# A change to a kernel

A Trainium2 kernel in Tile. Each change is traced through the code before it is run; then its result is given, and at the end why.

## The inputs

From the reference program:

~~~python
D_MODEL = 1024
BATCH = 1
SEQ = 256
DEPTH = 1
D_MIX = D_MODEL
D_POOL = D_MIX // 2
D_ATTN = D_MIX - D_POOL
POOL_WINDOWS = (2, 4, 8, 16)
N_POOL_GROUPS = len(POOL_WINDOWS)
POOL_GROUP_DIM = D_POOL // N_POOL_GROUPS
HEAD_DIM = 64
N_HEADS = D_ATTN // HEAD_DIM
DILATION_PAIRS = ((128, 1), (512, 4), (2048, 16))
Q_BLOCK = 128
D_PROJ_IN = D_POOL + 3 * D_ATTN
D_FF = 2816
N_MOD = 9
EPS = 1e-6
kernel_name = "hybrid_pool_dilated_attn_macaron_block"
_drawn_inputs = setup_inputs
def setup_inputs(seed: int = 0) -> dict:
    key = jax.random.key(seed)
    ks = jax.random.split(key, 20)
    f32 = jnp.float32
    L, D = DEPTH, D_MODEL
    def nrm(k, shape, fan_in, mult=1.0):
        return jax.random.normal(k, shape, f32) * (mult * fan_in ** -0.5)
    def gain(k, shape):
        return 1.0 + 0.05 * jax.random.normal(k, shape, f32)
    return {
        "x": jax.random.normal(ks[0], (BATCH, SEQ, D), f32),
        "c": jax.random.normal(ks[1], (BATCH, D), f32),
        "w_ada": nrm(ks[2], (L, D, N_MOD * D), D, 0.5),
        "b_ada": 0.02 * jax.random.normal(ks[3], (L, N_MOD * D), f32),
        "g_ffn1": gain(ks[4], (L, D)),
        "w1_gate": nrm(ks[5], (L, D, D_FF), D),
        "w1_up": nrm(ks[6], (L, D, D_FF), D),
        "w1_down": nrm(ks[7], (L, D_FF, D), D_FF),
        "g_mix": gain(ks[8], (L, D)),
        "w_in": nrm(ks[9], (L, D, D_PROJ_IN), D),
        "w_pool": nrm(ks[10], (L, N_POOL_GROUPS, POOL_GROUP_DIM, POOL_GROUP_DIM), POOL_GROUP_DIM),
        "pool_scale": gain(ks[11], (L, D_POOL)),
        "w_out": nrm(ks[12], (L, D_MIX, D), D_MIX),
        "g_ffn2": gain(ks[13], (L, D)),
        "w2_gate": nrm(ks[14], (L, D, D_FF), D),
        "w2_up": nrm(ks[15], (L, D, D_FF), D),
        "w2_down": nrm(ks[16], (L, D_FF, D), D_FF),
        "g_final": gain(ks[17], (D,)),
    }
def setup_inputs(seed=0):
    import zlib
    import numpy as np
    out = dict(_drawn_inputs(seed))
    spreads = {}
    factors = {'b_ada': 2.884, 'g_ffn1': 7.643, 'g_mix': 5.079, 'pool_scale': 5.448, 'g_ffn2': 7.552}
    for name, (base, spread) in spreads.items():
        noise = np.random.default_rng([zlib.crc32(name.encode()), seed]).standard_normal(out[name].shape)
        drawn = base * np.exp(spread * noise) if base else spread * noise
        out[name] = jnp.asarray(drawn.astype(out[name].dtype))
    for name, factor in factors.items():
        out[name] = (out[name] * factor).astype(out[name].dtype)
    return out
~~~

## The kernel

This version passes the check below.

~~~python
from contextlib import ExitStack, contextmanager
import numpy as np
import concourse.bass as bass
import concourse.tile as tile
from concourse import mybir
from concourse.bass import ts
from concourse.masks import make_identity
from concourse._compat import with_exitstack
F32 = mybir.dt.float32
F32R = mybir.dt.float32r
AF = mybir.ActivationFunctionType
ALU = mybir.AluOpType
P = 128
S = 256
NT = S // P
D = 1024
KD = D // P
DFF = 2816
NCH = DFF // 256
NMOD = 9
HEADS = 8
DH = 64
WINDOWS = (2, 4, 8, 16)
EPS = 1e-6
SH1, SC1, GT1, SH2, SC2, GT2, SH3, SC3, GT3 = range(NMOD)
LEAD = 4
HOLD = 4
AHEAD = 5
URGENT = 400
TURN = 3
TURN1 = 3
TURN2 = 3
AFTER1 = 3
T2 = 3
WOUT = (2, 0, 1, 3)
ADA = -60
EARLY = 0
FIRST = (0, 1, 4, 5, 2, 3)
WF1 = (1, 22)
WMIX = (0, 8)
WLEAD = (0, 4)
RAW = 4
SPIN = (4, 8, 8, 5)
PARTS = 11
PAD = 336
def lead_set(f, j):
    return (0, 1, 2, 3) if f == 1 or j < KD // 2 else (0, 1, 4, 5)
def plan():
    def pairs(m):
        return [("ada", (m * KD + 2 * i, m * KD + 2 * i + 1)) for i in range(KD // 2)]
    def both(sc, sh):
        return [("ada", (sc * KD + j, sh * KD + j)) for j in range(KD)]
    def ffn(f, first):
        units = []
        for ci in range(first, NCH):
            units += [("gu", (f, ci, 0)), ("gu", (f, ci, 1))]
            if 0 < ci < NCH - HOLD + 1:
                units.append(("down", (f, ci - 1)))
        return units + [("down", (f, ci)) for ci in range(NCH - HOLD, NCH)]
    def weave(main, extra, start, stop):
        out, done = [], 0
        for i, u in enumerate(main):
            out.append(u)
            upto = min(max(i + 1 - start, 0), stop - start) * len(extra) // (stop - start)
            out += extra[done:upto]
            done = max(done, upto)
        return out
    order = []
    first, third = both(SC1, SH1), both(SC3, SH3)
    for j in range(KD):
        if j == KD // 2:
            order += [("gu", (0, ci, 0)) for ci in (4, 5)]
        order += [first[j], ("lead", (0, j))]
    f1 = [("gu", (0, ci, 1)) for ci in (2, 3)] + [("down", (0, ci)) for ci in FIRST[:-1]]
    f1 += [u if u != ("down", (0, 5)) else ("down", (0, FIRST[-1])) for u in ffn(0, 6)]
    order += weave(f1, pairs(GT1) + both(SC2, SH2) + pairs(GT2)[:EARLY], *WF1)
    mix = [("win", (ci, h)) for ci in (1, 2, 3, 0) for h in range(2)] + [("wout", i) for i in WOUT]
    order += weave(mix, pairs(GT2)[EARLY:] + third[:KD // 2], *WMIX)
    order += weave([("lead", (1, j)) for j in range(KD)], third[KD // 2:], *WLEAD)
    f2 = ffn(1, LEAD)
    f2 = f2[:2] + [("down", (1, ci)) for ci in range(LEAD - 1)] + f2[2:]
    order += weave(f2, pairs(GT3), 8, len(f2) - 8)
    return order
def pack(inp):
    def f(name):
        return np.asarray(inp[name])
    adaT = f("w_ada")[0].T.reshape(NMOD * KD, P, D)
    gu, down = [], []
    for i in (1, 2):
        g = f(f"w{i}_gate")[0].reshape(KD, P, NCH, 256)
        u = f(f"w{i}_up")[0].reshape(KD, P, NCH, 256)
        gu.append(np.stack([g, u], axis=3))
        down.append(f(f"w{i}_down")[0].reshape(NCH, 2, P, D))
    win = f("w_in")[0].reshape(2, 4, P, 4, 512)
    wout = f("w_out")[0].reshape(4, 2, P, D)
    order = plan()
    w = np.empty((len(order), P, 2048), np.float32)
    for i, (kind, a) in enumerate(order):
        if kind == "ada":
            w[i].reshape(P, 2, D)[:] = adaT[list(a)].transpose(1, 0, 2)
        elif kind == "lead":
            w[i].reshape(P, LEAD, 2, 256)[:] = gu[a[0]][a[1], :, list(lead_set(*a))].transpose(1, 0, 2, 3)
        elif kind == "gu":
            w[i].reshape(P, 4, 2, 256)[:] = gu[a[0]][4 * a[2]:4 * a[2] + 4, :, a[1]].transpose(1, 0, 2, 3)
        elif kind == "down":
            w[i].reshape(P, 2, D)[:] = down[a[0]][a[1]].transpose(1, 0, 2)
        elif kind == "win":
            w[i].reshape(P, 4, 512)[:] = win[a[1], :, :, a[0]].transpose(1, 0, 2)
        else:
            w[i].reshape(P, 2, D)[:] = wout[a].transpose(1, 0, 2)
    vec = np.concatenate([
        f("b_ada")[0].reshape(NMOD * KD, P).T,
        f("g_ffn1")[0].reshape(KD, P).T,
        f("g_mix")[0].reshape(KD, P).T,
        f("g_ffn2")[0].reshape(KD, P).T,
        f("pool_scale")[0].reshape(4, P).T,
    ], axis=1)
    x = f("x")[0].reshape(NT, P, D).transpose(1, 0, 2).reshape(P, NT * D)
    wpool = f("w_pool")[0].transpose(1, 0, 2).reshape(P, 4 * P)
    return {
        "w": w, "vec": np.ascontiguousarray(vec), "x": np.ascontiguousarray(x),
        "c": np.ascontiguousarray(f("c")), "gf": np.ascontiguousarray(f("g_final")).reshape(1, D),
        "wpool": np.ascontiguousarray(wpool), "band": band(), "bias": bias_table(),
    }
def band():
    t = np.arange(S)
    out = np.zeros((P, 4, 2 * P + 16), np.float32)
    for g, win in enumerate(WINDOWS):
        cnt = np.minimum(t + 1, win).astype(np.float64)
        d = t[None, :] - t[:, None]
        b = np.where((d >= 0) & (d < win), 1.0 / cnt[None, :], 0.0) - (d == 0)
        out[:, g, :P + 16] = b[:P, :P + 16]
        out[:, g, P + 16:] = b[P:, P:]
    return out
def bias_table():
    d = P + np.arange(P)[:, None] - np.arange(S)[None, :]
    cnt = (d <= 128).astype(int) + (d % 4 == 0) + (d % 16 == 0)
    ok = (d >= 0) & (cnt > 0)
    out = np.empty((P, HEADS, S), np.float32)
    for h in range(HEADS):
        slope = 2.0 ** -(8.0 * (h + 1) / HEADS)
        out[:, h] = np.where(ok, slope * d - np.log(np.maximum(cnt, 1)), 1e30)
    return out.reshape(P, HEADS * S)
@with_exitstack
def block_kernel(ctx, tc, w, vec, x, c, gf, wpool, bandd, biasd, out):
    nc = tc.nc
    order = plan()
    const = ctx.enter_context(tc.tile_pool(name="const", bufs=1))
    tiny = ctx.enter_context(tc.tile_pool(name="tiny", bufs=2))
    lay = ctx.enter_context(tc.tile_pool(name="lay", bufs=1))
    rawp = ctx.enter_context(tc.tile_pool(name="rawp", bufs=RAW))
    hip = ctx.enter_context(tc.tile_pool(name="hip", bufs=PARTS))
    lop = ctx.enter_context(tc.tile_pool(name="lop", bufs=PARTS))
    npool = ctx.enter_context(tc.tile_pool(name="npool", bufs=3))
    work = ctx.enter_context(tc.tile_pool(name="work", bufs=2))
    dram = ctx.enter_context(tc.tile_pool(name="dram", bufs=1, space=bass.MemoryType.DRAM))
    accp = ctx.enter_context(tc.tile_pool(name="accp", bufs=4, space=bass.MemoryType.PSUM))
    psp = ctx.enter_context(tc.tile_pool(name="psp", bufs=4, space=bass.MemoryType.PSUM))
    mm = nc.tensor.matmul
    urgent = lambda: tc.high_priority(offset=URGENT)
    ffn1_pool = tc.tile_pool(name="ffn1", bufs=1, reuse_waits="tile")
    fp = [ffn1_pool.__enter__()]
    h = const.tile([P, NT * D], F32, name="h")
    cb = const.tile([P, D], F32, name="cb")
    ident = const.tile([P, P], F32, name="ident")
    lay.tile([P, PAD // 4], F32, name="lay")
    crow = work.tile([P, D], F32, name="crow", tag="gt", bufs=1)[0:1, :]
    vecs = const.tile([P, vec.shape[1]], F32, name="vecs")
    nc.sync.dma_start(h[:, 0:D], x[:, 0:D])
    nc.scalar.dma_start(crow, c)
    nc.sync.dma_start(h[:, D:2 * D], x[:, D:2 * D])
    nc.scalar.dma_start(vecs, vec)
    G1, PS = NMOD * KD, NMOD * KD + 3 * KD
    mod = const.tile([P, NMOD * KD], F32, name="mod")
    acol = const.tile([P, 3 * KD], F32, name="acol")
    make_identity(nc, ident)
    gains = const.tile([P, 3 * KD], F32, name="gains")
    mhalf = const.tile([P, 1], F32, name="mhalf")
    nc.gpsimd.memset(mhalf, -0.5)
    deps = const.tile([P, 1], F32, name="deps")
    nc.gpsimd.memset(deps, D * EPS)
    ones = work.tile([KD, P], F32, name="ones", tag="gs", bufs=1)[0:1, :]
    nc.vector.memset(ones, 1.0)
    pos = [0]
    ready = {}
    bulk = []
    queues = {}
    done_mod = set()
    place = {u: i for i, u in enumerate(order)}
    def order_dep(late, early, reason):
        tc.add_manual_dep(late, early.name, mybir.DependencyInfo(
            mybir.DependencyClass.NoSync, mybir.DependencyReason.DATA), reason=reason)
    @contextmanager
    def in_order():
        traced = nc.cur_bb.bb.instructions
        done, last = len(traced), {}
        yield last
        for i in traced[done:]:
            if i.engine in last:
                order_dep(i, last[i.engine], "in order")
            last[i.engine] = i
    def behind(cast, unit, kind):
        units, first = queues.get(cast.ins.engine, ((1e9, 1e9), None))
        if unit >= units[kind]:
            order_dep(cast.ins, first, "casts later")
    def casts_after(firsts, units):
        for f in firsts:
            queues[f.engine] = (units, f)
        for cast in bulk:
            if any(cast[0].ins.engine == f.engine for f in firsts):
                behind(*cast)
    def note(cast, unit, kind):
        bulk.append((cast, unit, kind))
        behind(cast, unit, kind)
    def fetch():
        i = pos[0]
        pos[0] += 1
        kind, a = order[i]
        raw = rawp.tile([P, 2048], F32, name=f"raw{i}", tag="raw")
        nc.sync.dma_start(raw, w[i])
        if kind == "ada":
            with tc.high_priority(offset=ADA if i >= 2 * KD else 0):
                for s, m in enumerate(a):
                    r = raw[:, ts(s, D)]
                    note(nc.vector.tensor_tensor_reduce(
                        r, r, cb, 1.0, vecs[:, m:m + 1], ALU.mult, ALU.add, mod[:, m:m + 1]), i, 1)
                    done_mod.add(m)
            return
        his, los = [], []
        for s in range(2):
            hi = hip.tile([P, 1024], F32R, name=f"hi{i}_{s}", tag="hi")
            lo = lop.tile([P, 1024], F32R, name=f"lo{i}_{s}", tag="lo")
            n = 1024 // (2 if i in (1, 2 * KD - 1) else 1)
            for o in range(0, 1024, n):
                src = raw[:, s * 1024 + o:s * 1024 + o + n]
                note(nc.scalar.copy(hi[:, o:o + n], src), i + s / 2, 0)
                note(nc.vector.tensor_tensor(lo[:, o:o + n], src, hi[:, o:o + n].bitcast(F32), ALU.subtract), i + s / 2, 0)
            his.append(hi)
            los.append(lo)
        ready[(kind, a)] = (his, los)
    def cols(halves, i):
        return halves[i // 2][:, ts(i % 2, 512)]
    def want(kind, a):
        i = place[(kind, a)]
        n = sum(1 for k, _ in order[i + 1:pos[0]] if k != "ada") if pos[0] > i else -1
        while pos[0] < len(order) and n < AHEAD:
            n += order[pos[0]][0] != "ada"
            fetch()
        return ready[(kind, a)]
    def split(hi_ap, lo_ap, src):
        nc.scalar.copy(hi_ap, src)
        nc.vector.tensor_tensor(lo_ap, src, hi_ap.bitcast(F32), ALU.subtract)
    def turn(src, name):
        pt = psp.tile([P, 4, P], F32, name=name, tag="ps")
        for i in range(4):
            nc.tensor.transpose(pt[:, i, :], src[:, ts(i, P)], ident)
        return pt
    def new_n(tag):
        return (npool.tile([P, KD, P], F32R, name=f"nh{tag}", tag="nh"),
                npool.tile([P, KD, P], F32R, name=f"nl{tag}", tag="nl"))
    def norm_rows(t, tag, accs, g, units):
        ss = None
        for b in range(2):
            tmp = work.tile([P, 512], F32, name=f"res{tag}{b}", tag="t2", bufs=T2)
            nc.vector.tensor_tensor(tmp, accs[b], g[:, ts(b, 512)], ALU.mult)
            hs = h[:, t * D + b * 512:t * D + b * 512 + 512]
            nc.vector.tensor_tensor(hs, hs, tmp, ALU.add)
            v = tiny.tile([P, 1], F32, name=f"v{tag}{b}", tag="v")
            nc.vector.tensor_tensor_reduce(tmp, hs, hs, 1.0, D * EPS if ss is None else ss, ALU.mult, ALU.add, v)
            ss = v
        r = tiny.tile([P, 1], F32, name=f"r{tag}", tag="r")
        nc.gpsimd.tensor_tensor(r, ss, mhalf, ALU.pow)
        xs = [work.tile([P, 512], F32, name=f"xs{tag}{b}", tag="t2", bufs=T2) for b in range(2)]
        rows = [nc.scalar.activation(xs[0], h[:, t * D:t * D + 512], AF.Copy, scale=r),
                nc.vector.tensor_scalar(xs[1], h[:, t * D + 512:t * D + D], r, None, ALU.mult)]
        casts_after([i.ins for i in rows], units)
        return xs
    def norm_mod(xs, which, shm, tag, t=None, xT=None):
        nh, nl = new_n(tag)
        with urgent(), in_order():
            for b in range(2):
                pt = turn(xs[b], f"xt{tag}{b}")
                if xT is not None and b == 1:
                    nc.scalar.copy(xT[:, :, ts(t, P)], pt)
                    continue
                n32 = work.tile([P, 4, P], F32, name=f"n32{tag}{b}", tag="t2", bufs=T2)
                for i in range(4):
                    j = 4 * b + i
                    a, s = acol[:, which * KD + j:which * KD + j + 1], mod[:, shm * KD + j:shm * KD + j + 1]
                    nc.scalar.activation(nh[:, j, :], pt[:, i, :], AF.Identity, bias=s, scale=a)
                    nc.scalar.activation(n32[:, i, :], pt[:, i, :], AF.Identity, bias=s, scale=a)
                    if i % 2:
                        nc.vector.tensor_tensor(nl[:, j - 1:j + 1, :], n32[:, i - 1:i + 1, :],
                                                nh[:, j - 1:j + 1, :].bitcast(F32), ALU.subtract)
        return nh, nl
    def scale_cols(which, scm, lo=0, hi=KD):
        assert all(m * KD + j in done_mod for j in range(lo, hi) for m in (scm, scm - 1))
        nc.vector.scalar_tensor_tensor(
            acol[:, which * KD + lo:which * KD + hi], mod[:, scm * KD + lo:scm * KD + hi], 1.0,
            gains[:, which * KD + lo:which * KD + hi], ALU.add, ALU.mult)
    def gate_rows(gtm, factor):
        assert all(gtm * KD + j in done_mod for j in range(KD))
        pt = psp.tile([KD, P], F32, name=f"gp{gtm}", tag="ps")
        nc.tensor.transpose(pt, mod[:, ts(gtm, KD)], ident)
        sb = work.tile([KD, P], F32, name=f"gs{gtm}", tag="gs", bufs=1)
        nc.scalar.activation(sb, pt, AF.Copy, scale=factor)
        d = dram.tile([KD, P], F32, name=f"gd{gtm}", tag=f"gd{gtm}")
        nc.scalar.dma_start(d, sb)
        g = work.tile([P, D], F32, name=f"gt{gtm}", tag="gt", bufs=1)
        nc.scalar.dma_start(g, d.rearrange("(o a) b -> o (a b)", o=1).to_broadcast([P, D]))
        return g
    def gemm(ps, nh, nl, k, whi, wlo, first, last):
        mm(ps, nh[:, k, :], whi, start=first, stop=False)
        mm(ps, nl[:, k, :], whi, start=False, stop=False)
        mm(ps, nh[:, k, :], wlo, start=False, stop=last)
    def ffn_chunk(f, ci, n, t, between={}):
        ps = psp.tile([P, 512], F32, name=f"gu{f}_{ci}_{t}", tag="ps")
        for hf in range(2):
            hi, lo = want("gu", (f, ci, hf))
            for k in range(4):
                if 4 * hf + k in between:
                    between[4 * hf + k]()
                gemm(ps, n[t][0], n[t][1], 4 * hf + k, cols(hi, k), cols(lo, k),
                     hf == 0 and k == 0, hf == 1 and k == 3)
        return ps
    def swiglu(f, ci, t, ps, pr=None):
        with urgent():
            sg = fp[0].tile([P, 256], F32, name=f"sg{f}_{ci}_{t}", tag="sg", bufs=2)
            nc.scalar.activation(sg, ps[:, 0:256], AF.Silu)
            if pr is None:
                pr = fp[0].tile([P, 256], F32, name=f"pr{f}_{ci}_{t}", tag="pr", bufs=4)
            nc.vector.tensor_tensor(pr, sg, ps[:, 256:512], ALU.mult)
        return pr
    def hidden_t(f, ci, t, pr):
        pt = psp.tile([P, 2, P], F32, name=f"ht{f}_{ci}_{t}", tag="ps")
        for i in range(2):
            nc.tensor.transpose(pt[:, i, :], pr[:, ts(i, P)], ident)
        hh = fp[0].tile([P, 2, P], F32R, name=f"hh{f}_{ci}_{t}", tag="hh", bufs=8)
        hl = fp[0].tile([P, 2, P], F32R, name=f"hl{f}_{ci}_{t}", tag="hl", bufs=8)
        with urgent():
            split(hh, hl, pt)
        return hh, hl
    def down(f, ci, t, hid, accs, banks=(0, 1)):
        hi, lo = want("down", (f, ci))
        hh, hl = hid
        for k in range(2):
            first, last = ci == 0 and k == 0, ci == NCH - 1 and k == 1
            for (a, ww, st, sp) in ((hh, hi, first, False), (hl, hi, False, False), (hh, lo, False, last)):
                for b in banks:
                    mm(accs[b], a[:, k, :], cols(ww, 2 * k + b), start=st, stop=sp)
    def new_acc(tag):
        return [[accp.tile([P, 512], F32, name=f"acc{tag}{t}{b}", tag="acc") for b in range(2)] for t in range(NT)]
    def lead_mod(which, scm, j, src, n):
        want("lead", (which // 2, j))
        with urgent():
            scale_cols(which, scm, j, j + 1)
            a, sh = acol[:, which * KD + j:which * KD + j + 1], mod[:, (scm - 1) * KD + j:(scm - 1) * KD + j + 1]
            n32 = work.tile([P, S], F32, name=f"n32l{which}{j}", tag="t2", bufs=T2)
            for t in range(NT):
                nc.scalar.activation(n[t][0][:, j, :], src[:, ts(t, P)], AF.Identity, bias=sh, scale=a)
            ends = [nc.scalar.activation(n32, src, AF.Identity, bias=sh, scale=a)]
            for t in range(NT):
                ends.append(nc.vector.tensor_tensor(n[t][1][:, j, :], n32[:, ts(t, P)], n[t][0][:, j, :].bitcast(F32),
                                                    ALU.subtract))
            if which == 0:
                u = place["lead", (0, j)]
                casts_after([i.ins for i in ends], (u + 0.5, u + 1))
    def lead_step(f, j, n, items, banks, tt=range(NT)):
        hi, lo = want("lead", (f, j))
        passes = ((0, hi), (1, hi), (0, lo))
        end = KD - 1 if f == 1 else KD // 2 - 1
        if j % (end + 1) < end:
            steps = [(p, ci, t) for p in range(3) for ci in items for t in tt]
        else:
            steps = [(p, ci, t) for ci in items for t in tt for p in range(3)]
        for p, ci, t in steps:
            a, ww = passes[p]
            last = j == KD - 1 or (ci, j) in ((2, end), (3, end))
            mm(banks[ci][t], n[t][a][:, j, :], cols(ww, lead_set(f, j).index(ci)), start=j == 0 and p == 0,
               stop=last and p == 2)
    def lead_out(f, banks, chunks):
        prl = [fp[0].tile([P, 4, 256], F32, name=f"prl{f}{b}", tag="prl", bufs=2) for b in range(2)]
        return {ci: [swiglu(f, ci, t, banks[ci][t], prl[i // 2][:, 2 * (i % 2) + t, :]) for t in range(NT)]
                for i, ci in enumerate(chunks)}
    def ffn_rest(f, ci0, n, prev, pci, accs, finish, gate):
        hid = {}
        for ci in range(ci0, NCH):
            ps0 = ffn_chunk(f, ci, n, 0)
            pr0 = swiglu(f, ci, 0, ps0)
            hid[pci] = [hidden_t(f, pci, t, prev[t]) for t in range(NT)]
            ps1 = ffn_chunk(f, ci, n, 1)
            pr1 = swiglu(f, ci, 1, ps1)
            if pci < NCH - HOLD:
                for t in range(NT):
                    down(f, pci, t, hid[pci][t], accs[t])
            prev, pci = [pr0, pr1], ci
            if ci == NCH - 2:
                gate()
        last = range(NCH - HOLD, NCH)
        for ci in last[:-1]:
            down(f, ci, 0, hid[ci][0], accs[0])
        hid[NCH - 1] = [hidden_t(f, NCH - 1, t, prev[t]) for t in range(NT)]
        down(f, NCH - 1, 0, hid[NCH - 1][0], accs[0])
        after = finish(0)
        for banks in ((0, 1),) if f == 0 else ((0,), (1,)):
            for ci in last:
                if after and ci == last[TURN]:
                    after()
                down(f, ci, 1, hid[ci][1], accs[1], banks)
    spin_ps = accp.tile([P, 2 * P], F32, name="spin", tag="acc")
    spin_in = ident.bitcast(mybir.dt.bfloat16)
    def spin(n):
        for _ in range(n):
            mm(spin_ps, spin_in[:, 0:P], spin_in, start=True, stop=True)
    def x_rows(t, b):
        return nc.scalar.activation(xs[t][:, ts(b, 512)], h[:, t * D + b * 512:t * D + b * 512 + 512], AF.Copy, scale=rs[t])
    def x_keep(t, b, pt):
        nc.scalar.copy(xT[b][:, :, ts(t, P)], pt)
    raw = [rawp.tile([P, 2048], F32, name=f"raw{i}", tag="raw") for i in range(2)]
    for r, ww in zip(raw, (w[0], w[1])):
        for s in range(2):
            nc.sync.dma_start(r[:, ts(s, D)], ww[:, ts(s, D)])
    pos[0] = 2
    his = [hip.tile([P, 1024], F32R, name=f"hi1_{s}", tag="hi") for s in range(2)]
    los = [lop.tile([P, 1024], F32R, name=f"lo1_{s}", tag="lo") for s in range(2)]
    ready[order[1]] = (his, los)
    xT = [fp[0].tile([P, 4, S], F32, name=f"xT{b}", tag="prl", bufs=2) for b in range(2)]
    xs, rs, turned = [], [], []
    n1 = [new_n(f"a{t}") for t in range(NT)]
    with in_order() as last:
        spin(SPIN[0])
        for b in range(2):
            pc = psp.tile([P, 512], F32, name=f"pc{b}", tag="ps")
            mm(pc, ones, crow[:, ts(b, 512)], start=True, stop=True)
            nc.scalar.activation(cb[:, ts(b, 512)], pc, AF.Silu)
        for t in range(NT):
            spin(SPIN[1 + t])
            xs.append(hip.tile([P, D], F32, name=f"xs{t}", tag="hi"))
            v = tiny.tile([P, 1], F32, name=f"vx{t}", tag="v")
            ht = h[:, ts(t, D)]
            nc.vector.tensor_tensor_reduce(xs[t], ht, ht, 1.0, D * EPS, ALU.mult, ALU.add, v)
            rs.append(tiny.tile([P, 1], F32, name=f"rx{t}", tag="r"))
            nc.gpsimd.tensor_tensor(rs[t], v, mhalf, ALU.pow)
            x_rows(t, 0)
            turned.append(turn(xs[t][:, 0:512], f"xt{t}0"))
        spin(SPIN[3])
        nc.vector.tensor_scalar(gains, vecs[:, G1:PS], float(D) ** 0.5, None, ALU.mult)
        for s, m in enumerate(order[0][1]):
            r = raw[0][:, ts(s, D)]
            nc.vector.tensor_tensor_reduce(r, r, cb, 1.0, vecs[:, m:m + 1], ALU.mult, ALU.add, mod[:, m:m + 1])
            done_mod.add(m)
        scale_cols(0, SC1, 0, 1)
        a, sh = acol[:, 0:1], mod[:, SH1 * KD:SH1 * KD + 1]
        n32 = work.tile([P, S], F32, name="n32l00", tag="t2", bufs=T2)
        for q in range(4):
            src = raw[1][:, ts(q, 512)]
            hi, lo = his[q // 2][:, ts(q % 2, 512)], los[q // 2][:, ts(q % 2, 512)]
            if q == 0:
                nc.vector.tensor_copy(hi, src)
                for t in range(NT):
                    nc.scalar.activation(n1[t][0][:, 0, :], turned[t][:, 0, :], AF.Identity, bias=sh, scale=a)
                    nc.vector.tensor_scalar(n32[:, ts(t, P)], turned[t][:, 0, :], a, sh, ALU.mult, ALU.add)
                for t in range(NT):
                    nc.vector.tensor_tensor(n1[t][1][:, 0, :], n32[:, ts(t, P)], n1[t][0][:, 0, :].bitcast(F32),
                                            ALU.subtract)
            else:
                nc.scalar.copy(hi, src)
                if q < 3:
                    x_keep(q - 1, 0, turned[q - 1])
            nc.vector.tensor_tensor(lo, src, hi.bitcast(F32), ALU.subtract)
    casts_after([last[e] for e in last if e in (nc.scalar.engine, nc.vector.engine)], (2, 2))
    nm = {}
    lead = {ci: [(psp if ci > 1 else accp).tile([P, 512], F32, name=f"ld{t}{ci}", tag="ps" if ci > 1 else "acc")
                 for t in range(NT)] for ci in range(LEAD)}
    for j in range(KD // 2):
        if j:
            lead_mod(0, SC1, j, xT[0][:, j, :], n1)
        lead_step(0, j, n1, (2, 3, 0, 1) if j else range(LEAD), lead)
        if j == 1:
            for t in range(NT):
                note(x_rows(t, 1), 4, 0)
    part = {}
    for ci in (2, 3):
        for t in range(NT):
            part[ci, t] = fp[0].tile([P, 512], F32, name=f"part{ci}{t}", tag="part", bufs=4)
            with urgent():
                nc.scalar.copy(part[ci, t], lead[ci][t])
    for ci in (4, 5):
        x_keep(ci - 4, 1, turn(xs[ci - 4][:, 512:D], f"xt{ci - 4}1"))
        lead[ci] = [psp.tile([P, 512], F32, name=f"ld{t}{ci}", tag="ps") for t in range(NT)]
        hi, lo = want("gu", (0, ci, 0))
        for t in range(NT):
            for k in range(KD // 2):
                gemm(lead[ci][t], n1[t][0], n1[t][1], k, cols(hi, k), cols(lo, k), k == 0, False)
    for j in range(KD // 2, KD):
        lead_mod(0, SC1, j, xT[1][:, j - KD // 2, :], n1)
        lead_step(0, j, n1, (4, 5, 0, 1), lead)
    prs = lead_out(0, lead, (4, 5, 0, 1))
    def second_half(ci, t):
        ps = psp.tile([P, 512], F32, name=f"sh{t}{ci}", tag="ps")
        hi, lo = want("gu", (0, ci, 1))
        for k in range(KD // 2):
            gemm(ps, n1[t][0], n1[t][1], KD // 2 + k, cols(hi, k), cols(lo, k), k == 0, k == KD // 2 - 1)
        pt = part[ci, t]
        with urgent():
            nc.vector.tensor_tensor(pt, pt, ps, ALU.add)
        return swiglu(0, ci, t, pt, pt[:, 0:256])
    def hids(ci):
        return [hidden_t(0, ci, t, prs[ci][t]) for t in range(NT)]
    def both_down(ci, hid):
        for t in range(NT):
            down(0, ci, t, hid[t], nm["acc"][t])
    def finish1(t):
        with urgent():
            if t == 0:
                scale_cols(1, SC2)
            xs = norm_rows(t, f"b{t}", nm["acc"][t], nm["g"],
                           (place["win", (1, 1)] + 0.5 if t == 0 else place["win", (3, 0)], place["win", (1, 0)]))
        return lambda: nm.update({t: norm_mod(xs, 1, SH2, f"b{t}")})
    prs[2] = [second_half(2, t) for t in range(NT)]
    h0 = hids(0)
    prs[3] = [second_half(3, 0)]
    h1 = hids(1)
    prs[3].append(second_half(3, 1))
    nm["acc"] = new_acc("f0")
    both_down(0, h0)
    h4 = hids(4)
    both_down(1, h1)
    h5 = hids(5)
    both_down(4, h4)
    h2 = hids(2)
    both_down(5, h5)
    both_down(2, h2)
    ffn_rest(0, 6, n1, prs[3], 3, nm["acc"], finish1, lambda: nm.update(g=gate_rows(GT1, 0.5)))
    ffn1_pool.__exit__(None, None, None)
    mix_pool = tc.tile_pool(name="mix", bufs=1, reuse_waits="tile")
    xp = mix_pool.__enter__()
    def zchunk(ci, t, scale=1.0, between={}):
        ps = accp.tile([P, 512], F32, name=f"zp{ci}{t}", tag="acc")
        for hf in range(2):
            hi, lo = want("win", (ci, hf))
            for k in range(4):
                if 4 * hf + k in between:
                    between[4 * hf + k]()
                gemm(ps, nm[t][0], nm[t][1], 4 * hf + k, cols(hi, k), cols(lo, k),
                     hf == 0 and k == 0, hf == 1 and k == 3)
        z = xp.tile([P, 512], F32, name=f"z{ci}{t}", tag="z", bufs=4)
        with urgent():
            nc.scalar.activation(z, ps, AF.Copy, scale=scale)
        return z
    qT = xp.tile([P, 4, S], F32, name="qT")
    kT = xp.tile([P, 4, S], F32, name="kT")
    probs = {}
    def scores(hd):
        hp, o = hd // 2, (hd % 2) * DH
        ps = psp.tile([P, 384], F32, name=f"sc{hd}", tag="ps")
        mm(ps[:, 0:P], qT[o:o + DH, hp, 0:P], kT[o:o + DH, hp, 0:P], start=True, stop=True)
        mm(ps[:, P:3 * P], qT[o:o + DH, hp, P:S], kT[o:o + DH, hp, :], start=True, stop=True)
        with urgent():
            if hd % 2 == 0:
                scores.bias = xp.tile([P, 2 * S], F32, name=f"bias{hd}", tag="bias", bufs=4)
                nc.scalar.dma_start(scores.bias, biasd[:, hd * S:hd * S + 2 * S])
            bias = scores.bias[:, ts(hd % 2, S)]
            p = xp.tile([P, 384], F32, name=f"p{hd}", tag="p", bufs=3)
            mx = tiny.tile([P, 2], F32, name=f"mx{hd}", tag="mx", bufs=4)
            den = tiny.tile([P, 2], F32, name=f"den{hd}", tag="den", bufs=4)
            rec = tiny.tile([P, 2], F32, name=f"rec{hd}", tag="rec", bufs=4)
            for t, sl in ((0, slice(0, P)), (1, slice(P, 3 * P))):
                nc.vector.tensor_tensor_reduce(p[:, sl], ps[:, sl], bias[:, P:S] if t == 0 else bias, 1.0, 3e38,
                                               ALU.add, ALU.min, mx[:, t:t + 1])
                nc.scalar.activation(p[:, sl], p[:, sl], AF.Exp, bias=mx[:, t:t + 1], scale=-1.0,
                                     accum_out=den[:, t:t + 1])
            nc.vector.reciprocal(rec, den)
            for t, sl in ((0, slice(0, P)), (1, slice(P, 3 * P))):
                nc.vector.tensor_scalar(p[:, sl], p[:, sl], rec[:, t:t + 1], None, ALU.mult)
        probs[hd] = p
    def heads_out(hp, v, y):
        pts = []
        for hd in (2 * hp, 2 * hp + 1):
            pt = psp.tile([P, 3, P], F32, name=f"pt{hd}", tag="ps")
            for i in range(3):
                nc.tensor.transpose(pt[:, i, :], probs[hd][:, ts(i, P)], ident)
            sb = xp.tile([P, 384], F32, name=f"pts{hd}", tag="pts", bufs=2)
            with urgent():
                nc.scalar.copy(sb, pt.rearrange("p a b -> p (a b)"))
            pts.append(sb)
        ps = psp.tile([P, S], F32, name=f"yt{hp}", tag="ps")
        for e in range(2):
            hd = 2 * hp + e
            o = slice(e * DH, e * DH + DH)
            mm(ps[o, :], v[0][:, ts(hd, DH)], pts[e][:, 0:S], start=True, stop=False)
            mm(ps[o, P:S], v[1][:, ts(hd, DH)], pts[e][:, S:384], start=False, stop=True)
        with urgent():
            for t in range(NT):
                split(y[t][0][:, 4 + hp, :], y[t][1][:, 4 + hp, :], ps[:, ts(t, P)])
    def pool_group(g, u, y):
        bands = xp.tile([P, 2 * P + 16], F32, name=f"bands{g}", tag="bands", bufs=4)
        nc.scalar.dma_start(bands, bandd[:, g])
        wp = xp.tile([P, P], F32, name=f"wp{g}", tag="wp", bufs=4)
        nc.scalar.dma_start(wp, wpool[:, ts(g, P)])
        ps = psp.tile([P, S], F32, name=f"po{g}", tag="ps")
        mm(ps[:, 0:P], u[0][:, ts(g, P)], bands[:, 0:P], start=True, stop=True)
        mm(ps[:, P:S], u[1][:, ts(g, P)], bands[:, P + 16:], start=True, stop=False)
        mm(ps[:, P:P + 16], u[0][:, ts(g, P)], bands[:, P:P + 16], start=False, stop=True)
        pl = xp.tile([P, S], F32, name=f"pl{g}", tag="pl", bufs=1)
        with urgent():
            nc.scalar.copy(pl, ps)
        p2 = psp.tile([P, S], F32, name=f"pw{g}", tag="ps")
        mm(p2, wp, pl, start=True, stop=True)
        with urgent():
            sc = vecs[:, PS + g:PS + g + 1]
            for t in range(NT):
                yh, yl = y[t]
                nc.scalar.activation(yh[:, g, :], p2[:, ts(t, P)], AF.Copy, scale=sc)
                nc.vector.scalar_tensor_tensor(yl[:, g, :], p2[:, ts(t, P)], sc, yh[:, g, :].bitcast(F32),
                                               ALU.mult, ALU.subtract)
    after = finish1(1)
    QS = -DH ** -0.5
    y = [new_n(f"y{t}") for t in range(NT)]
    z = {}
    def turn_heads(name, dst, t):
        def go():
            pt = turn(z[name], f"t{name}")
            with urgent():
                nc.scalar.copy(dst[:, :, ts(t, P)], pt)
        return go
    z["q0"] = zchunk(1, 0, QS)
    z["k0"] = zchunk(2, 0, 1.0, {AFTER1: after, 5: turn_heads("q0", qT, 0)})
    z["q1"] = zchunk(1, 1, QS, {3: turn_heads("k0", kT, 0)})
    z["k1"] = zchunk(2, 1, 1.0, {3: turn_heads("q1", qT, 1)})
    sc = [lambda hd=hd: scores(hd) for hd in range(HEADS)]
    ho = [lambda hp=hp: heads_out(hp, (z["v0"], z["v1"]), y) for hp in range(HEADS // 2)]
    z["v0"] = zchunk(3, 0, 1.0, {3: turn_heads("k1", kT, 1), 6: sc[0], 7: sc[1]})
    z["v1"] = zchunk(3, 1, 1.0, {1: sc[2]})
    z["u0"] = zchunk(0, 0, 1.0, {1: ho[0], 3: sc[3], 4: sc[4], 7: ho[1]})
    sc[5]()
    z["u1"] = zchunk(0, 1, 1.0, {1: sc[6], 3: ho[2], 4: sc[7], 6: lambda: nm.update(g2=gate_rows(GT2, 1.0))})
    for g in range(4):
        pool_group(g, (z["u0"], z["u1"]), y)
    ho[3]()
    mix_pool.__exit__(None, None, None)
    ffn2_pool = tc.tile_pool(name="ffn2", bufs=1, reuse_waits="tile")
    fp[0] = ffn2_pool.__enter__()
    acc2 = new_acc("m")
    xT3 = fp[0].tile([P, 4, S], F32, name="xT3", tag="prl", bufs=2)
    def wout(t, banks, after=None):
        for n, i in enumerate(WOUT):
            if after and n == TURN1:
                after()
            hi, lo = want("wout", i)
            yh, yl = y[t]
            for kk in range(2):
                k = 2 * i + kk
                for (a, ww, st, sp) in ((yh, hi, n + kk == 0, False), (yl, hi, False, False),
                                        (yh, lo, False, n == 3 and kk == 1)):
                    for b in banks:
                        mm(acc2[t][b], a[:, k, :], cols(ww, 2 * kk + b), start=st, stop=sp)
    n3 = {}
    def finish2(t):
        with urgent():
            if t == 0:
                scale_cols(2, SC3, 0, KD // 2)
            xs = norm_rows(t, f"c{t}", acc2[t], nm["g2"],
                           (place["lead", (1, 1)] + 0.5, place["lead", (1, 2)]) if t == 0 else
                           (place["lead", (1, 3)], place["lead", (1, 2)]))
        return lambda: n3.update({t: norm_mod(xs, 2, SH3, f"c{t}", t, xT3)})
    wout(0, (0, 1))
    after = finish2(0)
    wout(1, (0, 1), after)
    after = finish2(1)
    lead = [[None] * NT for ci in range(LEAD)]
    for t in range(NT):
        for ci in range(LEAD):
            lead[ci][t] = (psp if ci > 1 else accp).tile([P, 512], F32, name=f"le{t}{ci}", tag="ps" if ci > 1 else "acc")
        for j in range(KD // 2):
            if t == 0 and j == TURN2:
                after()
            lead_step(1, j, n3, range(LEAD), lead, (t,))
    for j in range(KD // 2, KD):
        lead_mod(2, SC3, j, xT3[:, j - KD // 2, :], n3)
        lead_step(1, j, n3, (2, 3, 0, 1), lead)
    gfb = fp[0].tile([P, D], F32, name="gfb")
    nc.scalar.dma_start(gfb, gf.to_broadcast([P, D]))
    nc.scalar.mul(gfb, gfb, float(D) ** 0.5)
    def finish3(t):
        with urgent():
            o = fp[0].tile([P, D], F32, name=f"o{t}", tag="prl", bufs=2)
            ss = tiny.tile([P, 4], F32, name=f"sso{t}", tag="sso", bufs=1)
            ht, g = h[:, ts(t, D)], nm["g3"]
            for part in (((0, 512),), ((512, 768), (768, D))):
                acc_b = nm["acc"][t][part[0][0] // 512]
                for a, b in part:
                    nc.vector.tensor_tensor(o[:, a:b], acc_b[:, a % 512:(b - 1) % 512 + 1], g[:, a:b], ALU.mult)
                for a, b in part:
                    nc.vector.tensor_tensor(ht[:, a:b], ht[:, a:b], o[:, a:b], ALU.add)
                for a, b in part:
                    sq = work.tile([P, 512], F32, name=f"sqo{t}{a}", tag="t2", bufs=T2)
                    n = (0, 512, 768).index(a)
                    nc.scalar.activation(sq[:, 0:b - a], ht[:, a:b], AF.Square, accum_out=ss[:, n:n + 1])
                    if n == 0:
                        nc.gpsimd.tensor_tensor(ss[:, 0:1], ss[:, 0:1], deps, ALU.add)
                for a, b in part:
                    nc.vector.tensor_tensor(o[:, a:b], ht[:, a:b], gfb[:, a:b], ALU.mult)
            v = tiny.tile([P, 1], F32, name=f"vo{t}", tag="v")
            nc.vector.tensor_scalar(v, ss[:, 1:2], ss[:, 2:3], ss[:, 0:1], ALU.add, ALU.add)
            r = tiny.tile([P, 1], F32, name=f"ro{t}", tag="r")
            nc.gpsimd.tensor_tensor(r, v, mhalf, ALU.pow)
            for a, b in ((0, 320), (320, 640)):
                nc.vector.tensor_scalar(o[:, a:b], o[:, a:b], r, None, ALU.mult)
                nc.sync.dma_start(out[t * P:(t + 1) * P, a:b], o[:, a:b])
            nc.scalar.activation(o[:, 640:D], o[:, 640:D], AF.Copy, scale=r)
            nc.scalar.dma_start(out[t * P:(t + 1) * P, 640:D], o[:, 640:D])
    prs = lead_out(1, lead, (2, 3, 0, 1))
    ps0 = ffn_chunk(1, LEAD, n3, 0)
    pr0 = swiglu(1, LEAD, 0, ps0)
    hid = [[hidden_t(1, ci, t, prs[ci][t]) for t in range(NT)] for ci in range(2)]
    ps1 = ffn_chunk(1, LEAD, n3, 1)
    pr1 = swiglu(1, LEAD, 1, ps1)
    nm["acc"] = new_acc("f1")
    for ci in range(LEAD):
        if ci > 1:
            hid.append([hidden_t(1, ci, t, prs[ci][t]) for t in range(NT)])
        for t in range(NT):
            down(1, ci, t, hid[ci][t], nm["acc"][t])
    ffn_rest(1, LEAD + 1, n3, [pr0, pr1], LEAD, nm["acc"], finish3, lambda: nm.update(g3=gate_rows(GT3, 0.5)))
    finish3(1)
    ffn2_pool.__exit__(None, None, None)
_INS = ["w", "vec", "x", "c", "gf", "wpool", "band", "bias"]
_OUTS = [((S, D), "float32")]
def kernel(**inputs):
    import concourse.bacc as _bacc
    from concourse.bass_utils import run_bass_kernel_spmd as _run
    packed = pack(inputs)
    nc = _bacc.Bacc("TRN2", target_bir_lowering=False, num_devices=1)
    arrays, args = {}, []
    for name in _INS:
        a = np.ascontiguousarray(packed[name])
        arrays[f"in_{name}_dram"] = a
        args.append(nc.dram_tensor(f"in_{name}_dram", a.shape, mybir.dt.from_np(a.dtype), kind="ExternalInput").ap())
    for i, (shape, dtype) in enumerate(_OUTS):
        dt = mybir.dt.from_np(np.dtype(dtype))
        args.append(nc.dram_tensor(f"out_{i}_dram", shape, dt, kind="ExternalOutput").ap())
    with tile.TileContext(nc) as tc:
        block_kernel(tc, *args)
    r = _run(nc, [arrays], core_ids=[0])
    return np.asarray(r.results[0]["out_0_dram"]).reshape(1, S, D)
~~~

## The check

Each version is built for the chip and then run in the instruction-level simulator with its race detector on. The run must end, and the outputs must be finite and agree with the reference within bounds. A version can fail by a data race, a semaphore race, a deadlock, NaN or inf, wrong values, a read of memory that it has not written, or a refusal by the build. The simulator fills memory that was never written with NaN and refuses most reads of bytes that still belong to an earlier tile. Tile gives a tile its slot at its first write; tiles of one tag take their slots in the order in which the code first writes them, while other ready work may be reordered; a deadlock over slots is found when the kernel is built.

## Change 1, to the kernel above

~~~diff
--- before.py
+++ after.py
@@ -37,7 +37,7 @@
 EARLY = 0
 FIRST = (0, 1, 4, 5, 2, 3)
 WF1 = (1, 22)
-WMIX = (0, 8)
+WMIX = (4, 12)
 WLEAD = (0, 4)
 RAW = 4
 SPIN = (4, 8, 8, 5)
@@ -185,6 +185,7 @@
     ready = {}
     bulk = []
     queues = {}
+    casts = {}
     done_mod = set()
     place = {u: i for i, u in enumerate(order)}
     def order_dep(late, early, reason):
@@ -197,8 +198,13 @@
         yield last
         for i in traced[done:]:
             if i.engine in last:
-                order_dep(i, last[i.engine], "in order")
-            last[i.engine] = i
+                order_dep(i, last[i.engine][1], "in order")
+            last[i.engine] = (last.get(i.engine, (i,))[0], i)
+    def line_up(*groups):
+        for (_, early), (late, _) in zip(groups, groups[1:]):
+            order_dep(late, early, "line up")
+    def halves_of(units, e):
+        return [(casts[u, s][e],) * 2 for u in units for s in range(2)]
     def behind(cast, unit, kind):
         units, first = queues.get(cast.ins.engine, ((1e9, 1e9), None))
         if unit >= units[kind]:
@@ -235,6 +241,7 @@
                 src = raw[:, s * 1024 + o:s * 1024 + o + n]
                 note(nc.scalar.copy(hi[:, o:o + n], src), i + s / 2, 0)
                 note(nc.vector.tensor_tensor(lo[:, o:o + n], src, hi[:, o:o + n].bitcast(F32), ALU.subtract), i + s / 2, 0)
+                casts[order[i], s] = bulk[-2][0].ins, bulk[-1][0].ins
             his.append(hi)
             los.append(lo)
         ready[(kind, a)] = (his, los)
@@ -258,6 +265,7 @@
     def new_n(tag):
         return (npool.tile([P, KD, P], F32R, name=f"nh{tag}", tag="nh"),
                 npool.tile([P, KD, P], F32R, name=f"nl{tag}", tag="nl"))
+    chain = {}
     def norm_rows(t, tag, accs, g, units):
         ss = None
         for b in range(2):
@@ -274,10 +282,11 @@
         rows = [nc.scalar.activation(xs[0], h[:, t * D:t * D + 512], AF.Copy, scale=r),
                 nc.vector.tensor_scalar(xs[1], h[:, t * D + 512:t * D + D], r, None, ALU.mult)]
         casts_after([i.ins for i in rows], units)
+        chain[tag, "rows"] = [(i.ins, i.ins) for i in rows]
         return xs
     def norm_mod(xs, which, shm, tag, t=None, xT=None):
         nh, nl = new_n(tag)
-        with urgent(), in_order():
+        with urgent(), in_order() as last:
             for b in range(2):
                 pt = turn(xs[b], f"xt{tag}{b}")
                 if xT is not None and b == 1:
@@ -292,6 +301,7 @@
                     if i % 2:
                         nc.vector.tensor_tensor(nl[:, j - 1:j + 1, :], n32[:, i - 1:i + 1, :],
                                                 nh[:, j - 1:j + 1, :].bitcast(F32), ALU.subtract)
+        chain[tag, "mod"] = [last[nc.scalar.engine], last[nc.vector.engine]]
         return nh, nl
     def scale_cols(which, scm, lo=0, hi=KD):
         assert all(m * KD + j in done_mod for j in range(lo, hi) for m in (scm, scm - 1))
@@ -468,7 +478,7 @@
                 if q < 3:
                     x_keep(q - 1, 0, turned[q - 1])
             nc.vector.tensor_tensor(lo, src, hi.bitcast(F32), ALU.subtract)
-    casts_after([last[e] for e in last if e in (nc.scalar.engine, nc.vector.engine)], (2, 2))
+    casts_after([last[e][1] for e in last if e in (nc.scalar.engine, nc.vector.engine)], (2, 2))
     nm = {}
     lead = {ci: [(psp if ci > 1 else accp).tile([P, 512], F32, name=f"ld{t}{ci}", tag="ps" if ci > 1 else "acc")
                  for t in range(NT)] for ci in range(LEAD)}
@@ -515,8 +525,17 @@
             if t == 0:
                 scale_cols(1, SC2)
             xs = norm_rows(t, f"b{t}", nm["acc"][t], nm["g"],
-                           (place["win", (1, 1)] + 0.5 if t == 0 else place["win", (3, 0)], place["win", (1, 0)]))
-        return lambda: nm.update({t: norm_mod(xs, 1, SH2, f"b{t}")})
+                           (place["win", (1, 1)] + 0.5 if t == 0 else place["win", (3, 0)], place["win", (1, 0)] + 1))
+        def after():
+            nm[t] = norm_mod(xs, 1, SH2, f"b{t}")
+            if t == 1:
+                r0, m0, r1, m1 = [chain[f"b{u}", kind] for u in range(NT) for kind in ("rows", "mod")]
+                soon = [halves_of([("win", (1, 1)), ("win", (2, 0))], e)[1:] for e in range(2)]
+                late = [halves_of([("win", (2, 1))], e) for e in range(2)]
+                line_up(r0[0], *soon[0], m0[0], *late[0], r1[0], m1[0])
+                line_up(r0[1], *soon[1], m0[1])
+                line_up(r1[1], *late[1], m1[1])
+        return after
     prs[2] = [second_half(2, t) for t in range(NT)]
     h0 = hids(0)
     prs[3] = [second_half(3, 0)]
@@ -663,7 +682,16 @@
             xs = norm_rows(t, f"c{t}", acc2[t], nm["g2"],
                            (place["lead", (1, 1)] + 0.5, place["lead", (1, 2)]) if t == 0 else
                            (place["lead", (1, 3)], place["lead", (1, 2)]))
-        return lambda: n3.update({t: norm_mod(xs, 2, SH3, f"c{t}", t, xT3)})
+        def after():
+            n3[t] = norm_mod(xs, 2, SH3, f"c{t}", t, xT3)
+            if t == 1:
+                r0, m0, r1, m1 = [chain[f"c{u}", kind] for u in range(NT) for kind in ("rows", "mod")]
+                soon = [halves_of([("lead", (1, 1)), ("lead", (1, 2))], e)[1:] for e in range(2)]
+                late = [halves_of([("lead", (1, 3))], e) for e in range(2)]
+                line_up(r0[0], *soon[0], m0[0], *late[0], r1[0], m1[0])
+                line_up(r0[1], *soon[1], m0[1])
+                line_up(r1[1], *late[1], m1[1])
+        return after
     wout(0, (0, 1))
     after = finish2(0)
     wout(1, (0, 1), after)
~~~

### Trace

1. Hunks in diff order.
- `WMIX = (4, 12)` moves the eight woven ada units in the mix part of `plan()`. This permutes the rows of `w` and the use of tags raw, hi and lo.
- `casts = {}`, a new dictionary.
- `in_order` stores a pair (first, last) per engine. `line_up` and `halves_of` are new.
- `fetch` records the scalar and vector cast of each half.
- `chain` records the rows in `norm_rows` and the modulation in `norm_mod`.
- `casts_after` in the prologue takes `last[e][1]`.
- `finish1`: the ada threshold becomes `place["win", (1, 0)] + 1`, and a new `after()` holds three `line_up` calls.
- `finish2`: a new `after()` with three `line_up` calls. Its `casts_after` thresholds are untouched.

2. The weave. `mix` has 8 win + 4 wout = 12 units. The extras are 4 GT2 pairs + `third[:4]` = 8. With start 4 and stop 12, `upto = min(max(i+1-4,0),8)*8//8`. At i=0..3 it is 0, at i=4 (win (3,0)) it is 1, at i=7 (win (0,1)) it is 4, and at i=11 (wout 3) it is 8. All eight are emitted. `pack` and the kernel both call `plan()`, so the rows agree.

3. Are the ada units traced before the asserts? `gate_rows(GT2)` runs in the `zchunk(0, 1, ...)` call, key 6. By then `want("win", (0, 1))` has fetched until five non-ada units follow it: wout 2, 0, 1, 3 and lead (1,0). All the GT2 pairs and `third[:4]` lie before lead (1,0), so `done_mod` holds them. `scale_cols(2, SC3, 0, KD // 2)` comes later still and is served by the same fetch.

4. The records. `order[i]` is `(kind, a)`, so `casts[("win",(1,1)), s]` matches the key used by `halves_of`. `bulk[-2]` is the scalar copy and `bulk[-1]` the vector subtract, so index 0 is scalar and index 1 vector. `chain` keys use tags "b0", "b1", "c0", "c1" in both functions. `rows` is [scalar, vector], and `chain[tag, "mod"]` is in the same order. With `xT` given, b=0 still issues vector subtracts, so both engines are in `last`. In the prologue `[1]` picks the same last instruction as before.

5. `line_up` semantics. For successive groups it calls `order_dep(late, early)`, making the first instruction of the next group depend on the last of the previous one. These edges stay on one engine.

6. `finish1`, scalar chain: r0, win(1,1) s1, win(2,0) s0, s1, m0, win(2,1) s0, s1, r1, m1. Does any existing edge point backwards? `casts_after` at t=1 puts casts with unit >= `place["win", (3, 0)]` behind r1. win(2,1) lies below (3,0), so it is only behind r0. At t=0 the threshold is win(1,1)+0.5, which agrees with r0 first. The directions are consistent.

7. Slots for that chain. hi has 11 slots. With win(2,1) s1 as index k, k-2,-3 are win(2,0), k-4,-5 win(1,1), k-6,-7 win(1,0), k-8,-9 down 10, k-10 down 9 s1 and k-11 down 9 s0. The copy therefore needs down 9 s0 released, whose last reader is `down(0, 9, 1)`. That reader needs `hid[9]` and the accumulators, not r1 or m0. The t2 tag (3 slots) is written res, res, xs, xs, n32, n32 for t=0 and then for t=1, in line with m0 before r1. On vector, r1, win(2,1), m1 stands with m0 earlier. The vector subtract of win(2,1) needs the scalar copy, which precedes r1 on scalar, and r1's vector row does not depend on r1's scalar row. No loop appears here.

8. The ada threshold in `finish1`. The first ada unit in mix now follows win(3,0), so `+ 1` leaves out no ada unit that the old number would have caught. Harmless.

9. `finish2`, scalar chain. `soon` is lead(1,1) s1, lead(1,2) s0, s1. `late` is `halves_of([("lead", (1, 3))], e)`. `line_up(r0[0], *soon[0], m0[0], *late[0], r1[0], m1[0])` gives: r0, three casts, m0, lead(1,3) s0, lead(1,3) s1, r1, m1. So r1's scalar activation (`xs[0]` of tag c1) depends on the scalar copy of lead(1,3) s1.

Question: is lead(1,3) below the threshold of `casts_after` at t=1, as win(2,1) was? The line reads `(place["lead", (1, 3)], place["lead", (1, 2)])`. Let p = `place["lead", (1, 3)]`. `note` gives the halves units p and p + 0.5, kind 0. `behind` tests `unit >= units[kind]`: p >= p is true, and p + 0.5 >= p is true. So `order_dep(cast.ins, first)` makes both scalar copies depend on `first`, the scalar row of r1.

10. Could that edge be missing? `casts_after([i.ins for i in rows], units)` walks `bulk` for casts already traced, and sets `queues[engine]` for casts traced afterwards. lead(1,3) is caught either way. `after()` for t=1 runs at `t == 0 and j == TURN2`, i.e. j=3, before `lead_step(1, 3, ...)`. `want("lead", (1, 2))` has fetched five weight units ahead, so `casts` holds lead(1,3) and no KeyError intervenes. The engine of `nc.scalar.copy` equals that of `rows[0]`.

11. Result of 9 and 10: copy lead(1,3) s1 waits for the c1 scalar row, and the c1 scalar row waits for copy lead(1,3) s1. This is a two-instruction cycle of scheduling edges on ScalarE. s0 joins it through s0 → s1. Neither can become ready in any order, whatever the slots. In block b the same arrangement escaped only because its threshold stood one unit past `late`.

12. The remaining edges. Vector in block c: r0, soon, m0 and r1, lead(1,3), m1. The `behind` edge (casts after r1) agrees with r1 first, so the vector chain is consistent. Ada units from lead(1,2) on stay behind the vector r1 and are in no cycle. No new operand, memory access or tile is added, and space is unchanged.

13. Weighing. The moved ada units, the records and block b hold. Block c contains a certain cycle between `casts_after` and `line_up`, present on every schedule and met when the scheduler orders the instructions at build, before any value exists. Forecast: a deadlock found in the build.

Verdict before the run: it deadlocks (chance of passing: 4 in 100).

### Result

The version deadlocked.

~~~text
DeadlockException: Deadlock detected!
Tile raw82_2752 (needed by I-2753, InstDMACopy from kernel.py::226) is waiting for a slot of tag 'raw' of pool 'rawp' (bufs=4); all of that tag's slots are held by raw78_2591, raw79_2595, raw80_2617, raw81_2621.
If the tiles on a line above must be live at the same time, raise bufs= for their tag or give some of them another tag.
  line 771, in kernel: with tile.TileContext(nc) as tc:
~~~

## Trying a fix

Steps 9 to 11 found it. raw79 is lead(1,3), whose scalar copies sit in that cycle; raw78 and raw80 are ada units and raw81 is lead(1,4), all behind the c1 rows, so raw82, lead(1,5), gets no slot. The weight threshold must start past lead(1,3).

~~~diff
--- before.py
+++ after.py
@@ -682,5 +682,5 @@
             xs = norm_rows(t, f"c{t}", acc2[t], nm["g2"],
                            (place["lead", (1, 1)] + 0.5, place["lead", (1, 2)]) if t == 0 else
-                           (place["lead", (1, 3)], place["lead", (1, 2)]))
+                           (place["lead", (1, 4)], place["lead", (1, 2)]))
         def after():
             n3[t] = norm_mod(xs, 2, SH3, f"c{t}", t, xT3)
~~~

With lead(1,4) as threshold, lead(1,3) stays behind the c0 rows only, and the new chain alone orders it around the c1 rows. Its copies need hi slots of wout 0 and wout 1, read in wout(1) before m0, and raw79 needs only raw75 cast. No tile or operand changes. The remaining risk is a slot loop through tag t2, where the vector row of c1 follows the scalar one; block b has the same shape and was passed. Chance of passing: 88 in 100.

The patched version passed the check.

The build now orders all instructions and the outputs pass, which confirms that the threshold was the fault and that no other hid behind it; the patched version was not run on a chip. The patch cures the fault for the check. It takes back no part of the change: `line_up` itself keeps the copies of lead(1,3) ahead of the c1 scalar row. No other line needs mending.

## Why change 1 failed

Edges from two sources must agree in direction: `casts_after` puts every cast at or above its threshold behind the row, and `line_up` puts its listed ScalarE casts in front of the same row. The rule that decides comes from the kernel's own code. The old kernel had the same threshold in `finish2` but no `line_up`, hence no reverse edge.

On a chip. The build stops while the instructions are being ordered, so no program exists and nothing reaches a chip.

The trace in hindsight. Steps 9 to 11 decided it. Two steps are false. Step 1 says that the weave permutes the use of tags raw, hi and lo, but ada units take no hi or lo tile and the weight units keep their order, so of the three only raw is permuted; nothing rests on it. Step 7 says "r1's vector row does not depend on r1's scalar row"; both rows write tiles of tag "t2", first written in code order, so `xs[1]` waits for `xs[0]`. This does no harm in block b, where the scalar copies of win (2,1) wait for neither c1-like row of t=1, and in block c it likely explains why the ada units held their raw slots. The recount confirms the eight woven units and the 11 hi slots. The patched version differs only in the threshold, so it settles that the new weave, the `+ 1` and block b get through this check together.

To carry over. When a change adds explicit order edges between casts and a row, compare each listed cast's unit with the threshold of the existing "casts after this row" rule, both halves and the equality case included; a cast that must precede the row has to lie below it.
